# A change to a kernel

A Trainium2 kernel in Tile. Each change is traced through the code before it is run; then its result is given, and at the end why.

## The inputs

From the reference program:

~~~python
D_MODEL = 1024
BATCH = 1
SEQ = 512
DEPTH = 2
CTX_LEN = 256
GRID_W = 64
HEAD_DIM = 64
MIX_DIM = D_MODEL
NORM_EPS = 1e-6
RWKV_HEADS = D_MODEL // 4 // HEAD_DIM
RWKV_DIM = RWKV_HEADS * HEAD_DIM
RWKV_W_LORA = 64
RWKV_A_LORA = 64
RWKV_G_LORA = 128
RWKV_COLS = 3 * RWKV_DIM + 2 * RWKV_W_LORA + 2 * RWKV_A_LORA + RWKV_G_LORA
RWKV_GN_EPS = 64e-5
MLA_HEADS = D_MODEL // 2 // HEAD_DIM
MLA_NOPE = 64
MLA_ROPE = 32
MLA_V = HEAD_DIM
MLA_QK = MLA_NOPE + MLA_ROPE
MLA_Q_RANK = D_MODEL // 2
MLA_KV_RANK = D_MODEL // 4
MLA_DIM = MLA_HEADS * MLA_V
MLA_COLS = MLA_Q_RANK + MLA_KV_RANK + MLA_ROPE
Q_BLOCK = 128
ROPE_BASE = 10000.0
MLSTM_HEADS = D_MODEL // 4 // HEAD_DIM
MLSTM_QK = HEAD_DIM // 2
MLSTM_V = HEAD_DIM
MLSTM_DIM = MLSTM_HEADS * MLSTM_V
MLSTM_CHUNK = 64
GATE_SOFTCAP = 15.0
MLSTM_COLS = 2 * MLSTM_HEADS * MLSTM_QK + 2 * MLSTM_DIM + 4 * MLSTM_HEADS
IN_COLS = RWKV_COLS + MLA_COLS + MLSTM_COLS
FFN_HIDDEN = -(-8 * D_MODEL // (3 * 256)) * 256
~~~

The reference program's inputs, by name, type and shape:

~~~text
x: float32 [1, 512, 1024]
c: float32 [1, 1024]
ctx: float32 [1, 256, 1024]
c_ctx: float32 [1024]
mod_w: float32 [2, 1024, 6144]
mod_b: float32 [2, 6144]
norm1_g: float32 [2, 1024]
norm2_g: float32 [2, 1024]
w_in: float32 [2, 1024, 2736]
w_out: float32 [2, 1024, 1024]
ffn_w_in: float32 [2, 1024, 5632]
ffn_w_out: float32 [2, 2816, 1024]
rwkv_mu: float32 [2, 1152]
rwkv_w0: float32 [2, 2, 256]
rwkv_w2: float32 [2, 2, 64, 256]
rwkv_a0: float32 [2, 2, 256]
rwkv_a2: float32 [2, 2, 64, 256]
rwkv_g2: float32 [2, 128, 256]
rwkv_k_k: float32 [2, 256]
rwkv_k_a: float32 [2, 256]
rwkv_r_k: float32 [2, 4, 64]
rwkv_ln_g: float32 [2, 256]
rwkv_ln_b: float32 [2, 256]
mla_q_norm_g: float32 [2, 512]
mla_w_uq: float32 [2, 512, 768]
mla_kv_norm_g: float32 [2, 256]
mla_w_ukv: float32 [2, 256, 1024]
mla_q_qknorm_g: float32 [2, 96]
mla_k_qknorm_g: float32 [2, 96]
mlstm_conv_w: float32 [2, 3, 256]
mlstm_conv_b: float32 [2, 256]
mlstm_i_b: float32 [2, 2, 4]
mlstm_f_b: float32 [2, 2, 4]
mlstm_norm_g: float32 [2, 256]
~~~

## The kernel

This version passes the check below. Parts that the changes do not touch are left out, as marked.

~~~python
import math
from contextlib import ExitStack
import numpy as np
import concourse.bass as bass
import concourse.tile as tile
from concourse import mybir
from concourse._compat import with_exitstack
F32 = mybir.dt.float32
F32R = mybir.dt.float32r
I32 = mybir.dt.int32
AF = mybir.ActivationFunctionType
ALU = mybir.AluOpType
AX = mybir.AxisListType
PSUM = bass.MemoryType.PSUM
DRAM = bass.MemoryType.DRAM
P = 128
D = 1024
KD = D // P
TL, TC = 512, 256
T = TL + TC
NT = T // P
DEPTH = 2
FH = 2816
KF = FH // P
PARTS = (8, 7, 7)
EPS = 1e-6
GN_EPS = 64e-5
CDEC = 0.5 * math.exp(-0.5)
QK_SCALE = 96.0 ** -0.5
MAGIC = float(0x5F3759DF)
N_IN = 22
COLS = {}
# ... lines 33 to 38 left out
N_COL = _n
MOD_PE = [m for k in range(5) for m in (k, KD + k)]
MOD_DVE = [(0, m) for m in range(48) if m not in MOD_PE] + [(1, m) for m in range(48)]
FIRST = (0, 1, 2, 5, 3, 6, 4, 7)
def constants():
# ... lines 44 to 59 left out
    c["c_maskn"] = np.tile(-0.5 * (s > t), (2, 1)).astype(f)
    lev = [(s // l == t // l) & (s % l < l // 2) & (t % l >= l // 2) for l in (32, 64)]
    c["c_lev"] = np.tile(np.stack(lev, 1), (2, 1, 1)).astype(f)
    c["c_id16"] = np.tile(np.eye(16, dtype=f)[None], (P, 1, 1))
# ... lines 64 to 66 left out
    c["c_r64"] = np.tile((np.arange(256) % 64 != 0).astype(f), (P, 1))
# ... lines 68 to 77 left out
def pack(inp):
# ... lines 79 to 81 left out
    def cm(w, width=P):
        *b, K, M = w.shape
        w = w.reshape(*b, K // P, P, M // width, width)
        n = len(b)
        return np.ascontiguousarray(w.transpose(*range(n), n + 2, n + 1, n, n + 3))
    def km(w):
        *b, K, M = w.shape
        n = len(b)
        return np.ascontiguousarray(w.reshape(*b, K // P, P, M).transpose(*range(n), n + 1, n, n + 2))
# ... lines 91 to 102 left out
    def heads(v, axis):
        s = v.shape
        v = v.reshape(*s[:axis], 2, 2, 64, *s[axis + 1:])
        return np.swapaxes(v, axis, axis + 1).reshape(s)
    wo = a["w_out"]
    o["w_out"] = cm(np.concatenate([heads(wo[:, :256], 1), wo[:, 256:]], 1))
    fi = cm(a["ffn_w_in"])
    o["ffn_in"] = np.ascontiguousarray(np.stack([fi[:, :KF], fi[:, KF:]], 2))
# ... lines 111 to 134 left out
def trunk(ctx, tc, I, out, dbg=None):
    nc = tc.nc
    pe, ve, ac, gp, sp = nc.tensor, nc.vector, nc.scalar, nc.gpsimd, nc.sync
    cst = ctx.enter_context(tc.tile_pool(name="cst", bufs=1))
    wp = ctx.enter_context(tc.tile_pool(name="wp", bufs=2))
    hp = ctx.enter_context(tc.tile_pool(name="hp", bufs=8))
    sm = ctx.enter_context(tc.tile_pool(name="sm", bufs=2))
    dr = ctx.enter_context(tc.tile_pool(name="dr", bufs=1, space=DRAM))
    def dump(name, ap):
        if dbg is not None and name in dbg:
            gp.dma_start(out=dbg[name], in_=ap)
    def const(name, pool=None):
        t = (pool or cst).tile(list(I[name].shape), F32, name=name, tag=name, bufs=1)
        sp.dma_start(out=t, in_=I[name])
        return t
# ... lines 150 to 156 left out
    one128 = cst.tile([P, P], F32, name="one128")
    gp.memset(one128, 1.0)
    idr = cst.tile([P, P], F32R, name="idr")
    ac.activation(idr, ident, AF.Copy)
    def col(l, name, j=0, n=1):
        a = COLS[name][0] + j
        return cols[:, l, a:a + n]
    def rsqrt(dst, src, w, tag):
        t = sm.tile([P, 24], F32, name="nwt" + tag, bufs=1)[:, :w]
        ve.tensor_scalar(dst.bitcast(I32), src.bitcast(I32), 1, None, ALU.logical_shift_right)
        ve.tensor_scalar(dst.bitcast(I32), dst.bitcast(I32), -1.0, MAGIC, ALU.mult, ALU.add)
        for _ in range(3):
            ve.tensor_tensor(t, dst, dst, ALU.mult)
            ve.scalar_tensor_tensor(t, t, -0.5, src, ALU.mult, ALU.mult)
            i = ve.scalar_tensor_tensor(dst, t, 1.5, dst, ALU.add, ALU.mult)
        return i
    def split(hi, lo, src, en=ve):
        ac.activation(hi, src, AF.Copy)
        return en.tensor_tensor(lo, src, hi.bitcast(F32), ALU.subtract)
    def weight(src, k, m):
        raw = wp.tile([P, 1024], F32, name="wr", bufs=2)[:, :k * m].rearrange("p (k m) -> p k m", m=m)
        hi = wp.tile([P, 1024], F32R, name="wh", bufs=2)[:, :k * m].rearrange("p (k m) -> p k m", m=m)
        lo = wp.tile([P, 1024], F32R, name="wl", bufs=2)[:, :k * m].rearrange("p (k m) -> p k m", m=m)
        sp.dma_start(out=raw, in_=src)
        split(hi, lo, raw)
        return hi, lo
    def pages(n, order=None):
        t = {k: hp.tile([P, 2, T], F32R, name="hpage") for k in order or range(n)}
        return [(t[k][:, 0], t[k][:, 1]) for k in range(n)]
    def mm3(o, a, b, start, stop):
        pe.matmul(o, a[0], b[0], start=start, stop=False)
        pe.matmul(o, a[0], b[1], start=False, stop=False)
        pe.matmul(o, a[1], b[0], start=False, stop=stop)
    KORD = (0, 1, 6, 7, 2, 3, 4, 5)
    def spans(nt):
        return ((0, TL), (TL, nt)) if nt > TL else ((0, nt),)
    def gemm(pool, parts, act, ranges, order=None):
        kl = [(h, lo, j, k0 + j) for h, lo, k0 in parts for j in order or range(h.shape[1])]
        for a, b in ranges:
            ps = pool.tile([P, 512], F32, name="gm")[:, :b - a]
            for i, (h, lo, j, k) in enumerate(kl):
                for n, (x, y) in enumerate(((h, 0), (h, 1), (lo, 0))):
                    pe.matmul(ps, x[:, j], act[k][y][:, a:b], start=(i == 0 and n == 0),
                              stop=(i == len(kl) - 1 and n == 2))
            yield ps, a, b
    sc = cst.tile([P, KD, 2], F32, name="sc")
# ... lines 203 to 205 left out
    mods = [cst.tile([P, 48, 2], F32, name=f"mod{l}") for l in range(DEPTH)]
    gains = [cst.tile([P, 2, KD, 2], F32, name=f"gain{l}") for l in range(DEPTH)]
    def mod_pe(k, wk, bufs, pool):
        ps = pool.tile([P, 512], F32, name="mps")[:, :4].rearrange("p (m s) -> p m s", s=2)
        for i in range(2):
            w = wk.tile([P, KD, P], F32, name="wm", bufs=bufs)
            sp.dma_start(out=w, in_=I["mod_p"][2 * k + i])
            for j in range(KD):
                mm = pe.matmul(ps[:, i], w[:, j], sc[:, j], start=(j == 0), stop=(j == KD - 1))
        m = slice(k, k + KD + 1, KD)
        ve.tensor_tensor(mods[0][:, m], ps, modb[:, 0, m].unsqueeze(2).to_broadcast([P, 2, 2]), ALU.add)
        gain(0, 0, k, k + 1)
        return mm
    def silu_rows(wk):
        cb = wk.tile([P, 2, D], F32, name="cB", bufs=1)
        t = wk.tile([P, 2, D], F32, name="cT2", bufs=1)
        sp.dma_start(out=cb, in_=I["cB"])
        ac.activation(t, cb, AF.Tanh, scale=0.5)
        for s in range(2):
            ve.scalar_tensor_tensor(cb[:, s], t[:, s], 1.0, cb[:, s], ALU.add, ALU.mult)
        return cb, t
    def mod_dve(l, m, cb, t, wk, bufs):
        w = wk.tile([P, D], F32, name="wm", bufs=bufs)
        md = sp.dma_start(out=w, in_=I["mod_d"][MOD_DVE.index((l, m))])
        for s in ((1, 0) if l == 0 or m < 16 else (0,)):
            ve.tensor_tensor_reduce(out=t[:, s], in0=w, in1=cb[:, s], scale=0.5, scalar=modb[:, l, m:m + 1],
                                    op0=ALU.mult, op1=ALU.add, accum_out=mods[l][:, m, s:s + 1])
        return md
    def gain(l, which, a=0, b=KD):
        n = 1 if l == DEPTH - 1 and which == 1 else 2
        s = mods[l][:, 24 * which + 8 + a:24 * which + 8 + b, :n]
        g = col(l, ("g1", "g2")[which], a, b - a).unsqueeze(2).to_broadcast([P, b - a, n])
        ve.scalar_tensor_tensor(gains[l][:, which, a:b, :n], s, 1.0, g, ALU.add, ALU.mult)
    def norm_stat(acc, X, k, a, b, tmp, en):
        if k == 0:
            ac.activation(acc[:, a:b], X[:, k, a:b], AF.Square)
        else:
            sq = tmp.tile([P, 512], F32, name="sq")[:, :b - a]
            ac.activation(sq, X[:, k, a:b], AF.Square)
            en.tensor_tensor(acc[:, a:b], acc[:, a:b], sq, ALU.add)
    def norm_scale(acc, rng, pm):
        a0 = rng[0][0]
        w = (rng[-1][1] - a0) // P
        ss = pm.tile([P, 512], F32, name="ss", bufs=1)
        for n in range(w):
            pe.matmul(ss[:, n:n + 1], acc[:, a0 + n * P:a0 + n * P + P], ones1, start=True, stop=True)
        rs = sm.tile([P, 8], F32, name="rs")[:, :w]
        ms = sm.tile([P, 8], F32, name="ms")[:, :w]
        ve.tensor_scalar(ms, ss[:, :w], 1.0 / D, EPS, ALU.mult, ALU.add)
        i = rsqrt(rs, ms, w, "n")
        out = []
        for a, b in rng:
            bc = pm.tile([P, 512], F32, name="psm")[:, :b - a]
            for n in range((b - a) // P):
                r = rs[:, (a - a0) // P + n:(a - a0) // P + n + 1]
                pe.matmul(bc[:, n * P:(n + 1) * P], r.to_broadcast([P, P]), ident, start=True, stop=True)
            out.append((bc, a, b))
        return out, i
    def norm_page(l, which, X, h, bc, k, a, b, tmp):
        s = int(a >= TL)
        u = tmp.tile([P, 512], F32, name="hu", bufs=3)[:, :b - a]
        ve.tensor_tensor(u, X[:, k, a:b], bc, ALU.mult)
        ac.activation(u, u, AF.Identity, bias=mods[l][:, 24 * which + k, s:s + 1],
                      scale=gains[l][:, which, k, s:s + 1])
        split(h[k][0][:, a:b], h[k][1][:, a:b], u, (ve, gp)[k % 2])
    zs = [dr.tile([N_IN - 8, P, T], F32, name=f"zs{l}") for l in range(DEPTH)]
    ktd = dr.tile([8, 96, T], F32, name="ktd")
    qtd = dr.tile([8, 96, T], F32, name="qtd")
    xs = dr.tile([P, KD, TL], F32, name="xs")
    def in_weight(l, m):
        return [(*weight(I["w_in"][l, m], KD, P), 0)]
    def pads(z):
        for i in (0, 513, 770):
            gp.memset(z[:, i:i + 1], 0.0)
    def shift(t, z, u, c, n):
        e = 769 if n > TL else 512
        ve.tensor_tensor(u[:, :e], z[:, 0:e], z[:, 2:e + 2], ALU.add)
        for a, b in ((0, TL), (TL, n)):
            if b > a:
                o = a + (a > 0)
                i = ve.scalar_tensor_tensor(t[:, a:b], u[:, o:o + b - a], c, t[:, a:b], ALU.mult, ALU.add)
        return i
    ORDER = ((4, 5, 0, 1, 2, 3), (5, 4, 3, 2, 1, 0))
    WK = [(p, j, slice(64 * j, 64 * j + 64), slice(64 - 64 * j, 128 - 64 * j)) for p in range(2) for j in range(2)]
    def joint(a0, a1):
        return bass.AP(tensor=a0.tensor, offset=a0.offset,
                       ap=[list(a0.ap[0]), [a1.offset - a0.offset, 2]] + [list(x) for x in a0.ap[1:]])
    def rwkv_in(l, ctx_out, h, rp, rq, tp, pm, pc, each):
        nt = T if ctx_out else TL
        der = rp.tile([P, 24], F32, name="der")
# ... lines 296 to 300 left out
        vt, yt = (rp.tile([P, 2, T], F32, name=n) for n in ("vt", "yt"))
        rr, kx, kk = (rq.tile([P, 2, T], F32, name=n) for n in ("rr", "kx", "kk"))
        wa = [q.tile([P, T], F32, name="wa") for q in (rp, rq)]
        vx = tp.tile([P, 2, T], F32, name="vx", bufs=1)
        dst = [rr[:, 0], rr[:, 1], kx[:, 0], kx[:, 1], vx[:, 0], vx[:, 1], *wa]
        for m in (2, 3, 6, 7, 4, 5, 0, 1):
            n = nt if m in (0, 1) else T
            z = tp.tile([P, 772], F32, name="zp")
# ... lines 309 to 314 left out
            u = tp.tile([P, 772], F32, name="zu")
# ... lines 316 to 319 left out
        ssk = pm.tile([P, 512], F32, name="psm")[:, :24].rearrange("p (n h) -> p n h", h=4)
        for p in range(2):
            sq = tp.tile([P, 772], F32, name="zu")
# ... lines 323 to 325 left out
        ks = rp.tile([P, 24], F32, name="ks")
        kr = rp.tile([P, 24], F32, name="kr")
        ve.tensor_scalar(ks, ssk.rearrange("p n h -> p (n h)"), 1e-24, None, ALU.max)
        rsqrt(kr, ks, 24, "r")
        krr = tp.tile([P, 772], F32, name="zu")[:4, :T]
        for a, b in ((0, 4), (4, 6)):
            pk = pm.tile([P, 512], F32, name="psm")
# ... lines 333 to 335 left out
        for p in range(2):
            for a, b in ((0, 512), (512, T)):
                bc = pm.tile([P, 512], F32, name="psm")[:, :b - a]
# ... lines 339 to 341 left out
        for n in range(NT):
            ps = pm.tile([P, 512], F32, name="psm")
# ... lines 344 to 347 left out
        bs = rp.tile([P, NT, 4], F32, name="bs")
        psb = pm.tile([P, 512], F32, name="psm")[:, :24].rearrange("p (n h) -> p n h", h=4)
        for p in range(2):
            rk = tp.tile([P, 772], F32, name="zu")
# ... lines 352 to 357 left out
    def rwkv_scan(l, ctx_out, data, wk, pm, pc):
        rr, kx, kk, vt, yt, wa, bs, der = data
        hw = wk.tile([P, 8], F32, name="hw", bufs=1)
        ve.tensor_scalar(hw, cols[:, l, COLS["w0"][0]:COLS["a0"][1]], 0.5, None, ALU.mult)
        lora = wk.tile([P, 2, 256], F32, name="lora", bufs=1)
# ... lines 363 to 365 left out
        S = wk.tile([P, 2, 2, 64], F32, name="st")
        gp.memset(S, 0.0)
        flat = lambda ap: ap.rearrange("p a b -> p (a b)")
        el = lambda: wk.tile([P, 2, 2, P], F32, name="el", bufs=4)
        q64 = lambda n, **k: wk.tile([P, 2, 2, 2, 64], F32, name=n, **k)
        f8 = lambda t: t[:, :, :, :, :].rearrange("p d a c b -> p (d a c) b")
        flat8 = lambda t: t[:, :, :, :, :].rearrange("p d a c b -> p (d a c b)")
        ps512 = lambda: pm.tile([P, 512], F32, name="psm")
        v8 = lambda t: t.rearrange("p (q b) -> p q b", b=64)
        b8 = lambda m: m.unsqueeze(1).to_broadcast([P, 8, 64])
        def prep(nd, has_y):
            tok = [slice(n * P, (n + 1) * P) for n in nd]
            both = lambda t: joint(t[:, :, tok[0]], t[:, :, tok[1]])
            def lowrank(i):
                t = el()
                ps = [ps512()[:, :256].rearrange("p (a t) -> p a t", a=2) for d in range(2)]
                for p in range(2):
                    for d in range(2):
                        hr = slice(64 * d, 64 * d + 64)
                        pe.matmul(ps[d][:, p], lora[hr, i, p * P:(p + 1) * P], wa[i][hr, tok[d]], start=True, stop=True)
                for d in range(2):
                    for p in range(2):
                        c = 4 * i + 2 * d + p
                        ac.activation(t[:, d, p], ps[d][:, p], AF.Tanh, scale=0.5, bias=hw[:, c:c + 1])
                return t
# ... lines 391 to 397 left out
            ex = wk.tile([P, 2, 2, 2, 65], F32, name="ex", bufs=1)
# ... lines 399 to 404 left out
            wl = wk.tile([P, 2, 2, 2], F32, name="wl", bufs=2)
# ... lines 406 to 416 left out
            pr = wk.tile([P, 2, 2, 2, 2, 64], F32, name="pr")
            kb = wk.tile([P, 2, 2, 2, 2, 64], F32, name="kb", bufs=1)
# ... lines 419 to 438 left out
            U = q64("ntr")
            ve.tensor_tensor(f8(U), pnv, b8(maskn), ALU.mult)
            nq = 2 if has_y else 1
            av = wk.tile([P, 2, 2, 2, 2, 64], F32, name="av", bufs=1)
            ar = wk.tile([P, 2, 2, 2, 2, 64], F32, name="ar")
# ... lines 444 to 457 left out
            kt = wk.tile([P, 2, 2, 2, 2, 64], F32, name="kt")
# ... lines 459 to 466 left out
            vu = wk.tile([P, 2, 2, 2, 2, 64], F32, name="vu")
# ... lines 468 to 479 left out
            tb = lambda: wk.tile([P, 16, 2, 16], F32, name="tb")
# ... lines 481 to 484 left out
            N = wk.tile([P, 16, 16], F32, name="nb", bufs=1)
            X = wk.tile([P, 16, 16], F32, name="xb", bufs=1)
# ... lines 487 to 491 left out
            tm = wk.tile([P, 512], F32, name="iz", bufs=1)
# ... lines 493 to 498 left out
            W = wk.tile([P, 8, 8], F32, name="wb", bufs=1)
# ... lines 500 to 505 left out
            MT, M = q64("imt"), q64("im")
# ... lines 507 to 511 left out
            def each(x, y):
                o = pm.tile([P, 512], F32, name="inv")
                for q, (d, p, c) in enumerate(dpc):
                    a, b = (x, y) if not isinstance(x, tuple) else (x[d], y[d])
                    for j in range(2):
                        hr = slice(64 * j, 64 * j + 64)
                        pe.matmul(v8(o)[hr, q], a[hr, d, p, c], b[hr, d, p, c], start=True, stop=True)
                return o
            pz = each(U, M)
            Z = q64("iz", bufs=1)
# ... lines 522 to 527 left out
            Z = q64("iz", bufs=1)
# ... lines 529 to 535 left out
        def scan(nd, has_y, pr, ar, kt, vu, x1, mf, wl):
# ... lines 537 to 540 left out
            for e in range(2):
                cd = (e, 1 - e)
                pA = pc.tile([P, 2, 2, 2, 64], F32, name="pA")
                pB = pc.tile([P, 2, 2, 2, 64], F32, name="pB")
                for d, p, j, hr in dpj:
                    pe.matmul(pA[hr, 0, d, p], pr[hr, d, p, cd[d], 0], S[hr, d, p], start=True, stop=True)
                xsb = wk.tile([P, 2, 2, 64], F32, name="xsb", bufs=1)
# ... lines 548 to 555 left out
                S2 = wk.tile([P, 2, 2, 64], F32, name="st")
# ... lines 557 to 570 left out
                S = S2
        for i in range(NT):
            nd = (ORDER[0][i], ORDER[1][i])
            has_y = ctx_out or nd[0] < 4
            scan(nd, has_y, *prep(nd, has_y))
    def rwkv_post(l, ctx_out, data, y, wk, pm):
        rr, kx, kk, vt, yt, wa, bs, der = data
        nn = (T if ctx_out else TL) // P
        g2 = wk.tile([P, 256], F32, name="g2", bufs=1)
        sp.dma_start(out=g2, in_=I["g2"][l])
        n_ = nn * P
        z = wk.tile([P, 772], F32, name="gz", bufs=1)
# ... lines 583 to 590 left out
        u = wk.tile([P, 772], F32, name="gu", bufs=1)
# ... lines 592 to 595 left out
        half = lambda: wk.tile([P, 256], F32, name="ph", bufs=3)
        st = wk.tile([P, 3, NT, 4], F32, name="pst", bufs=1)
# ... lines 598 to 609 left out
        for n in range(nn):
# ... lines 611 to 617 left out
            py = pm.tile([P, 512], F32, name="psm")
            pgt = pm.tile([P, 512], F32, name="psm")
# ... lines 620 to 632 left out
    LAT_ONLY = (8, 9, 10, 11, 12, 16, 20, 21)
    def in_rest(l, ctx_out, h, krt, wk, pool):
        for m in (15, 13, 14, 9, 10, 11, 12, 16, 17, 18, 19, 20, 21, 8):
            n = TL if (not ctx_out and m in LAT_ONLY) else T
            for ps, a, b in gemm(pool, in_weight(l, m), h, spans(n)):
                z = wk.tile([P, 512], F32, name="ze", bufs=1)[:, :b - a]
                ac.activation(z, ps, AF.Copy)
                if m > 15 or m < 15:
                    sp.dma_start(out=zs[l][m - 8, :, a:b], in_=z)
                    continue
                pt = pool.tile([P, 512], F32, name="gm")[:, :(b - a) // P * 48].rearrange("p (n c) -> p n c", c=48)
# ... lines 644 to 646 left out
    def page(wk, l, m, n, tag, **kw):
        t = wk.tile([P, 772], F32, name=tag, **kw)[:, :n]
        sp.dma_start(out=t, in_=zs[l][m - 8, :, :n])
        return t
    def mla_up(l, ctx_out, wk, pm, krt):
        nq = T if ctx_out else TL
        qkg, rope = const("qkg", wk), const("c_rope", wk)
        def latent(tiles, gname, n, tag):
            ss = pm.tile([P, 512], F32, name="ss", bufs=1)[:, :8]
            nn, K = n // P, len(tiles)
            parts = pages(K)
            for j, m in enumerate(tiles):
                z = page(wk, l, m, n, "lz")
                sq = wk.tile([P, 772], F32, name="lz")[:, :n]
# ... lines 661 to 668 left out
            ms = wk.tile([P, 8], F32, name="ms")[:, :nn]
            rs = wk.tile([P, 8], F32, name=f"rs{tag}", bufs=1)[:, :nn]
# ... lines 671 to 673 left out
        def up(act, wt, n, M):
            ps = pm.tile([P, 512], F32, name="up")[:, :M]
            for k in range(len(act)):
                mm3(ps, [x[:, n * P:(n + 1) * P] for x in act[k]], wt[k], k == 0, k == len(act) - 1)
            return ps
        def up_weight(name, K, a, b):
            wt = []
            for k in range(0, K, 2):
                hi, lo = weight(I[name][l, :, k:k + 2, a:b], 2, b - a)
                wt += [(hi[:, i], lo[:, i]) for i in range(2)]
            return wt
        rt = wk.tile([P, 2, 4, 64], F32, name="rt", bufs=1)
# ... lines 686 to 691 left out
        def rotate(dst, src, i, n, H):
            if n >= 4:
                ve.tensor_tensor(dst, src, rows[:, l, 32 * i:32 * i + 32].unsqueeze(1).to_broadcast([P, H, 32]),
                                 ALU.mult)
                return
            b = wk.tile([P, 4, 32], F32, name="rb")
            for a in range(2):
                ve.tensor_tensor(b[:, :H, 16 * a:16 * a + 16], src[:, :, 16 - 16 * a:32 - 16 * a],
                                 rt[:, i, n, 32 + 16 * a:48 + 16 * a].unsqueeze(1).to_broadcast([P, H, 16]), ALU.mult)
            ve.tensor_tensor(dst, src, rt[:, i, n, 0:32].unsqueeze(1).to_broadcast([P, H, 32]), ALU.mult)
            ve.tensor_tensor(dst, dst, b[:, :H], ALU.add)
        def by_channel(src, H, dst, n, h0):
            for a in range(0, H, 4):
                ps = pm.tile([P, 512], F32, name="bc")
                for h in range(4):
                    pe.transpose(ps[:96, h * P:(h + 1) * P], src[:, a + h], ident)
                t = wk.tile([96, 4, P], F32, name="stg", bufs=3)
                ac.activation(t, ps[:96, :512].rearrange("p (h b) -> p h b", b=P), AF.Copy)
                sp.dma_start(out=dst[h0 + a:h0 + a + 4, :, n * P:(n + 1) * P].rearrange("h c t -> c h t"), in_=t)
        kn_ = lambda: wk.tile([P, 8, 96], F32, name="kn", bufs=4)
        sq_ = lambda: wk.tile([P, 512], F32, name="ksq")
        ckv, rkv = latent((13, 14), "kvn", T, "kv")
        kr2 = wk.tile([P, NT, 32], F32, name="kr2", bufs=1)
        ks = wk.tile([P, NT], F32, name="ks1", bufs=1)
# ... lines 716 to 722 left out
        for n in range(NT):
            ps = up(ckv, wt, n, 512)
            st = wk.tile([P, 2, 8], F32, name="qst")
# ... lines 726 to 736 left out
        V = [[hp.tile([P, 2, T], F32R, name="hpage")[:, :, :].rearrange("p a (n b) -> p (a n) b", b=256)
# ... lines 738 to 747 left out
        for a in range(2):
            wt = up_weight("uq", 4, 384 * a, 384 * a + 384)
            for n in range(nq // P):
                ps = up(cq, wt, n, 384)
                st = wk.tile([P, 2, 8], F32, name="qst")
# ... lines 753 to 760 left out
                qr = wk.tile([P, 4, 32], F32, name="qr")
# ... lines 762 to 765 left out
    def mla_attend(l, ctx_out, y, V, wk, pm):
        nq = T if ctx_out else TL
        psum = lambda: pm.tile([P, 512], F32, name="mx")
        qkg = const("qkg", wk)
        def load(h):
            r = []
            for src, i, n in ((ktd, 1, T), (qtd, 0, nq)):
                t = wk.tile([96, T], F32, name="kq", bufs=2)[:, :n]
                sp.dma_start(out=t, in_=src[h, :, :n])
                hi, lo = (wk.tile([97, T], F32R, name=f"k{i}{j}")[:, :n] for j in range(2))
# ... lines 776 to 782 left out
        def maxima(kq, q0, q1, k0):
            kh, kl, qh, ql = kq
            mx = wk.tile([P, 4, 2], F32, name="mx")
            mr = wk.tile([P, 4], F32R, name="mr")
# ... lines 787 to 800 left out
        def attend(h, kq, q0, q1, k0):
            kh, kl, qh, ql = kq
            w, qs = (q1 - q0) * P, slice(q0 * P, q1 * P)
            po = pm.tile([P, 512], F32, name="po", bufs=1)
            acc = wk.tile([P, 512], F32, name="acc")
            kts = range(k0 // P, NT)
            for kt in kts:
                ks = slice(kt * P, (kt + 1) * P)
                ps = pm.tile([P, 512], F32, name="st")[:, :w]
# ... lines 810 to 812 left out
                e = acc if kt == kts[0] else wk.tile([P, 512], F32, name="pe", bufs=3)
                ac.activation(e[:, :w], ps, AF.Exp, scale=QK_SCALE)
                th = wk.tile([P, 512], F32R, name="pth")
                tl = wk.tile([P, 512], F32R, name="ptl")
# ... lines 817 to 826 left out
            r = wk.tile([P, 512], F32, name="rden", bufs=1)
# ... lines 828 to 835 left out
        def run(g):
            if g is not None:
                next(g, None)
# ... lines 839 to 842 left out
        for i, (h, *rg) in enumerate(jobs):
# ... lines 844 to 850 left out
            for _ in attend(h, kq[h], *rg):
                run(nxt)
            for _ in nxt or ():
                pass
    def gates(l, krt, Q, wk, pool):
        psum = lambda: pool.tile([P, 512], F32, name="gm")
        room = [wk.tile([P, 512], F32, name="el", bufs=4) for _ in range(3)]
        used = [0, 0, 0]
        def small(i, *s):
            n = math.prod(s)
            t = room[i][:, used[i]:used[i] + n]
            used[i] += n
            if len(s) == 1:
                return t
            names = "abcd"[:len(s)]
            return t.rearrange(f"p ({' '.join(names)}) -> p {' '.join(names)}", **dict(zip(names, s)))
# ... lines 867 to 870 left out
        G = small(0, NT, 2, 8)
# ... lines 872 to 888 left out
        R = NT * 8
# ... lines 890 to 898 left out
        row = sm.tile([1, 3 * R], F32, name="grow", bufs=1)
# ... lines 900 to 906 left out
        mi = sm.tile([P, 1], F32, name="gmi", bufs=1)[:R]
# ... lines 908 to 925 left out
    def mlstm(l, ctx_out, y, wk, pm, Q):
        nt = T if ctx_out else TL
        tri, qsel = const("c_tri", wk), const("c_qsel", wk)
        cwh = wk.tile([P, 8], F32, name="cwh", bufs=1)
        qk = []
        for j in range(2):
            n = nt if j == 0 else T
            z = wk.tile([P, 772], F32, name="mz", bufs=3)
# ... lines 934 to 939 left out
            t = wk.tile([P, 772], F32, name="mz", bufs=3)
# ... lines 941 to 948 left out
            o = wk.tile([P, T], F32, name=f"mqk{j}", bufs=1)
# ... lines 950 to 955 left out
        kt = wk.tile([P, NT, P], F32, name="mkt", bufs=1)
        va = wk.tile([P, NT, 4, 65], F32, name="mva", bufs=1)
        gp.memset(va[:, :, :, 64:65], 1.0)
        vz = [page(wk, l, 18 + j, T, "mz", bufs=3) for j in range(2)]
        for n in range(NT):
            ps = pm.tile([P, 512], F32, name="psm")
# ... lines 962 to 966 left out
        hs = wk.tile([P, NT, 256], F32, name="hs", bufs=1)
        seen = set()
        C = []
        for d in range(2):
            c = wk.tile([P, 4, 65], F32, name=f"C{d}", bufs=1)
            gp.memset(c, 0.0)
            C.append(c)
        def chunk(d, i, n):
            has_y = ctx_out or n < 4
            tok = slice(n * P, (n + 1) * P)
            c4 = slice(4 * d, 4 * d + 4)
            pbn = pm.tile([P, 512], F32, name="psm")
            pb = pbn[:, :P]
            sb = wk.tile([P, 4, 32], F32, name="sb", bufs=1)
            gp.tensor_copy(sb, Q[:, 2, i, c4].unsqueeze(2).to_broadcast([P, 4, 32]))
            pe.matmul(pb, sb[:, :, :].rearrange("p h b -> p (h b)"), ident, start=True, stop=True)
            end = P - 1 if d == 0 else 0
            so = wk.tile([P, 1], F32, name="so")
            ve.tensor_copy(so, pb[:, end:end + 1])
            if has_y:
                qd = wk.tile([P, P], F32, name="qd")
                ve.tensor_tensor(qd, q[:, tok], pb, ALU.mult)
                pss = pm.tile([P, 512], F32, name="psm")
                pbg = pm.tile([P, 512], F32, name="psm")
                qz = wk.tile([P, 4, P], F32, name="m4", bufs=3)
                gp.tensor_tensor(qz, q[:, tok].unsqueeze(1).to_broadcast([P, 4, P]),
                                 qsel[:, :].unsqueeze(2).to_broadcast([P, 4, P]), ALU.mult)
                pe.matmul(pss, k[:, tok], qz[:, :, :].rearrange("p h t -> p (h t)"), start=True, stop=True)
                for h in range(4):
                    cl = slice(h * P, (h + 1) * P)
                    pe.matmul(pbg[:, cl], Q[:, 0, i, 4 * d + h:4 * d + h + 1].to_broadcast([P, P]), ident,
                              start=True, stop=True)
                s = wk.tile([P, 4, P], F32, name="m4", bufs=3)
                ve.tensor_tensor(s, pss.rearrange("p (h t) -> p h t", t=P),
                                 tri[:, d].unsqueeze(1).to_broadcast([P, 4, P]), ALU.mult)
                x = wk.tile([P, 4, P], F32, name="m4", bufs=3)
                for h in range(4):
                    ve.tensor_scalar(x[:, h], pbg[:, h * P:(h + 1) * P], Q[:, 1, i, 4 * d + h:4 * d + h + 1], 0.0,
                                     ALU.add, ALU.min)
                ac.activation(x, x, AF.Exp)
                ve.tensor_tensor(x, x, s, ALU.mult)
                pn = pbn[:, P:P + 260].rearrange("p (h b) -> p h b", b=65)
                pe.matmul(pn.rearrange("p h b -> p (h b)"), qd, C[d][:, :, :].rearrange("p h b -> p (h b)"),
                          start=True, stop=False)
                for h in range(4):
                    pe.matmul(pn[:, h], x[:, h], va[:, n, h], start=False, stop=(h == 3))
                r = wk.tile([P, 4, 1], F32, name="mr")
                ve.scalar_tensor_tensor(r, pn[:, :, 64:65], -1.0, Q[:, 4, i, c4].unsqueeze(2), ALU.mult, ALU.max)
                ve.tensor_tensor(r, r, pn[:, :, 64:65], ALU.max)
                ve.reciprocal(r, r)
                hv = hs[:, n].rearrange("p (h b) -> p h b", b=64)
                rb = r.to_broadcast([P, 4, 64])
                if n in seen:
                    t = wk.tile([P, 4, 64], F32, name="m1")
                    ve.tensor_tensor(t, pn[:, :, 0:64], rb, ALU.mult)
                    gp.tensor_tensor(hv, hv, t, ALU.add)
                else:
                    seen.add(n)
                    ve.tensor_tensor(hv, pn[:, :, 0:64], rb, ALU.mult)
            if i == NT - 1:
                return
            kd = wk.tile([P, 4, 32], F32, name="kd4", bufs=1)
            gp.tensor_tensor(kd, kt[:, n].rearrange("p (h b) -> p h b", b=32),
                             Q[:, 3, i, c4].unsqueeze(2).to_broadcast([P, 4, 32]), ALU.mult)
            pc = pm.tile([P, 512], F32, name="psm")[:, :260].rearrange("p (h b) -> p h b", b=65)
            pe.matmul(pc.rearrange("p h b -> p (h b)"), kd[:, :, :].rearrange("p h b -> p (h b)"),
                      va[:, n].rearrange("p h b -> p (h b)"), start=True, stop=True)
            cl = wk.tile([P, 4, 65], F32, name="cl", bufs=1)
            ve.tensor_tensor(cl, pc, qsel[:, :].unsqueeze(2).to_broadcast([P, 4, 65]), ALU.mult)
            ve.scalar_tensor_tensor(C[d], C[d], so, cl, ALU.mult, ALU.add)
        for i in range(NT):
            for d in range(2):
                chunk(d, i, ORDER[d][i])
        nn = nt // P
        st = wk.tile([P, 2, 24], F32, name="mst", bufs=1)
        ng = wk.tile([P, 2], F32, name="ng", bufs=1)
        ve.tensor_scalar(ng, col(l, "mn", 0, 2), 0.5, None, ALU.mult)
        so = []
        for j in range(2):
            z = page(wk, l, 20 + j, nt, "mz", bufs=3)
            ac.activation(z[:, :nt], z[:, :nt], AF.Tanh, scale=0.5)
            ve.tensor_scalar(z[:, :nt], z[:, :nt], 1.0, ng[:, j:j + 1], ALU.add, ALU.mult)
            so.append(z)
        for n in range(nn):
            sq = wk.tile([P, 256], F32, name="m1")
            ac.activation(sq, hs[:, n], AF.Square)
            ve.tensor_reduce(st[:, 0, 4 * n:4 * n + 4], sq[:, :].rearrange("p (h b) -> p h b", b=64), AX.X, ALU.add)
        w = 4 * nn
        ve.tensor_scalar(st[:, 0, :w], st[:, 0, :w], 1.0 / 64, EPS, ALU.mult, ALU.add)
        rsqrt(st[:, 1, :w], st[:, 0, :w], w, "m")
        for n in range(nn):
            hv = hs[:, n].rearrange("p (h b) -> p h b", b=64)
            ve.tensor_tensor(hv, hv, st[:, 1, 4 * n:4 * n + 4].unsqueeze(2).to_broadcast([P, 4, 64]), ALU.mult)
            ps = pm.tile([P, 512], F32, name="psm")
            for j in range(2):
                pe.transpose(ps[:, j * P:(j + 1) * P], hs[:, n, j * P:(j + 1) * P], ident)
            tok = slice(n * P, (n + 1) * P)
            for j in range(2):
                ve.tensor_tensor(y[:, 6 + j, tok], ps[:, j * P:(j + 1) * P], so[j][:, tok], ALU.mult)
    def residual(l, which, X, m, ps, a, b):
        s = int(a >= TL)
        return ve.scalar_tensor_tensor(X[:, m, a:b], ps, mods[l][:, 24 * which + 16 + m, s:s + 1], X[:, m, a:b],
                                       ALU.mult, ALU.add)
    def xload(X, l):
        for k in range(KD):
            if l == 0:
                sp.dma_start(out=X[:, k], in_=I["xT"][:, k])
            else:
                sp.dma_start(out=X[:, k, :TL], in_=xs[:, k])
    def pool(name, bufs=2, side="left", space=None):
        kw = {"space": space} if space is not None else {"side": side}
        return tc.tile_pool(name=name, bufs=bufs, **kw)
    def behind(marks):
        st = ExitStack()
        for i in marks:
            st.enter_context(tc.issue_after(i.ins))
        return st
    early = ExitStack()
    xm = early.enter_context(pool("xm"))
    with pool("x0") as xp, pool("p0", 2, space=PSUM) as pm:
        X = xp.tile([P, KD, T], F32, name="X", bufs=1)
        acc = xp.tile([P, T], F32, name="acc", bufs=1)
        h = pages(KD, FIRST)
        for k in FIRST[:2]:
            mod_pe(k, xp, 12, pm)
        cb, t = silu_rows(xm)
        xload(X, 0)
        rows = const("rows")
        kbs = const("c_kb")
        r64 = const("c_r64")
        mask = const("c_mask")
        maskn = const("c_maskn")
        lev = const("c_lev")
        id16 = const("c_id16")
        pmk = const("c_pmk")
        hrow = const("c_hrow")
        for k in range(KD):
            for a, b in spans(T):
                norm_stat(acc, X, k, a, b, xp, ve)
        bcs, i = norm_scale(acc, spans(T), pm)
        for k in FIRST:
            if k >= 5:
                with tc.issue_after(i.ins):
                    for m in (k, KD + k):
                        md = mod_dve(0, m, cb, t, xp, 12)
                gain(0, 0, k, k + 1)
            elif k >= 2:
                mm = mod_pe(k, xp, 12, pm)
            for bc, a, b in bcs:
                norm_page(0, 0, X, h, bc, k, a, b, xp)
    marks = (md, mm)
    todo = [(0, m) for m in range(16, 48)] + [(1, m) for m in range(48)]
    def mod_some(n, wk, bufs, ins):
        with tc.issue_after(ins.ins):
            for _ in range(min(n, len(todo))):
                mod_dve(*todo.pop(0), cb, t, wk, bufs)
    for l in range(DEPTH):
        ctx_out = l < DEPTH - 1
        nt = T if ctx_out else TL
        krt = sm.tile([P, NT, 48], F32, name="krt", bufs=1)
        Q = sm.tile([P, 5, NT, 8], F32, name="Q", bufs=1)
        rstack, mstack = ExitStack(), ExitStack()
        rp = rstack.enter_context(pool(f"rp{l}", 1, "right"))
        with pool(f"pm{l}", 2, space=PSUM) as pm, pool(f"pc{l}", 1, space=PSUM) as pc, \
                pool(f"pt{l}", 2, space=PSUM) as pgm, pool(f"rq{l}", 1, "right") as rq:
            with pool(f"tp{l}") as tp, behind(marks if l == 0 else ()):
                data = rwkv_in(l, ctx_out, h, rp, rq, tp, pm, pgm, lambda i: mod_some(2 if l == 0 else 0, xm, 4, i))
            early.close()
            with pool(f"rg{l}") as wk:
                rwkv_scan(l, ctx_out, data, wk, pm, pc)
                in_rest(l, ctx_out, h, krt, wk, pgm)
                gates(l, krt, Q, wk, pgm)
        y = mstack.enter_context(pool(f"y{l}", 1)).tile([P, KD, T], F32, name="y")
        with ExitStack() as st:
            psb = st.enter_context(pool(f"pb{l}", 3, space=PSUM))
            wm = st.enter_context(pool(f"ml{l}"))
            with pool(f"po{l}", 2, "right") as wk:
                rwkv_post(l, ctx_out, data, y, wk, psb)
            rstack.close()
            mlstm(l, ctx_out, y, wm, psb, Q)
            with pool(f"mu{l}") as wk, pool(f"pu{l}", 2, space=PSUM) as pm:
                V = mla_up(l, ctx_out, wk, pm, krt)
            with pool(f"ma{l}") as wk, pool(f"pa{l}", 2, space=PSUM) as pm:
                mla_attend(l, ctx_out, y, V, wk, pm)
        dump(f"y{l}", y[:, :, :nt])
        with ExitStack() as st:
            xp = st.enter_context(pool(f"x{l + 1}", 1, "right"))
            X = xp.tile([P, KD, T], F32, name="X")
            xload(X, l)
            tmp = st.enter_context(pool(f"ft{l}", 2, "right"))
            pgm = st.enter_context(pool(f"pf{l}", 4, space=PSUM))
            pm = st.enter_context(pool(f"ps{l}", 2, space=PSUM))
            if l == 0:
                cb, t = silu_rows(tmp)
            yh = pages(KD, KORD)
            for k in KORD:
                split(yh[k][0][:, :nt], yh[k][1][:, :nt], y[:, k, :nt])
            mstack.close()
            fp = st.enter_context(pool(f"f{l}", 2, "right"))
            def add(which, get, act, order, each, after=None):
                if after is not None:
                    rng = spans(nt) if nt > TL else ((0, 256), (256, 512))
                    acc = tmp.tile([P, T], F32, name="acc", bufs=1)
                    last = KD - 2
                else:
                    last = KD
                for m in range(last):
                    for ps, a, b in gemm(pgm, get(m), act, spans(nt), order):
                        i = residual(l, which, X, m, ps, a, b)
                        if after is not None:
                            norm_stat(acc, X, m, a, b, tmp, gp)
                    each(m, i)
                if after is None:
                    return
                tail = [(m, get(m)) for m in range(last, KD)]
                gain(*after)
                hn = None
                for a, b in rng:
                    for m, w in tail:
                        for ps, _, _ in gemm(pgm, w, act, ((a, b),), order):
                            residual(l, which, X, m, ps, a, b)
                            norm_stat(acc, X, m, a, b, tmp, ve)
                    if hn is None:
                        hn = pages(KD)
                    bc = norm_scale(acc, ((a, b),), pm)[0][0][0]
                    for k in range(KD):
                        norm_page(*after, X, hn, bc, k, a, b, tmp)
                return hn
            h = add(0, lambda m: [(*weight(I["w_out"][l, m], KD, P), 0)], yh, KORD, lambda m, i: mod_some((1 + (m < 2)) if l == 0 else 0, tmp, 3, i), (l, 1))
            dump(f"xm{l}", X[:, :, :nt])
            k0 = 0
            for part, size in enumerate(PARTS):
                hid = []
                for j in range(k0, k0 + size):
                    wg = [(*weight(I["ffn_in"][l, j, 0], KD, P), 0)]
                    wu = [(*weight(I["ffn_in"][l, j, 1], KD, P), 0)]
                    hh = fp.tile([P, 2, T], F32R, name="hid", bufs=PARTS[0])
                    for (pgt, a, b), (pup, _, _) in zip(gemm(pgm, wg, h, spans(nt)), gemm(pgm, wu, h, spans(nt))):
                        t2 = fp.tile([P, 512], F32, name="ft")[:, :b - a]
                        ac.activation(t2, pgt, AF.Tanh, scale=0.5)
                        ve.scalar_tensor_tensor(t2, t2, 1.0, pgt, ALU.add, ALU.mult)
                        ve.scalar_tensor_tensor(t2, t2, 0.5, pup, ALU.mult, ALU.mult)
                        hl = split(hh[:, 0, a:b], hh[:, 1, a:b], t2)
                    hid.append((hh[:, 0], hh[:, 1]))
                    mod_some(2, tmp, 3, hl)
                def done(m, ins):
                    if l == DEPTH - 1 and part == len(PARTS) - 1:
                        sp.dma_start(out=out[:, m], in_=X[:, m, :TL])
                    elif part < 2:
                        mod_some(1, tmp, 3, ins)
                last = part == len(PARTS) - 1 and l + 1 < DEPTH
                if last:
                    mod_some(len(todo), tmp, 3, hl)
                h2 = add(1, lambda m: [(*weight(I["ffn_out"][l, m, :, k0:k0 + size], size, P), 0)], hid, None, done,
                         (l + 1, 0) if last else None)
                k0 += size
            h = h2
            dump(f"x{l}", X[:, :, :nt])
            if l + 1 < DEPTH:
                for k in range(KD):
                    sp.dma_start(out=xs[:, k], in_=X[:, k, :TL])
def kernel(**inputs):
    import concourse.bacc as bacc
    from concourse.bass_utils import run_bass_kernel_spmd
    arrays = pack(inputs)
    nc = bacc.Bacc("TRN2", target_bir_lowering=False, num_devices=1)
    ins = {n: nc.dram_tensor(f"in_{n}", a.shape, mybir.dt.from_np(a.dtype), kind="ExternalInput").ap()
           for n, a in arrays.items()}
    out = nc.dram_tensor("out_0", (P, KD, TL), F32, kind="ExternalOutput").ap()
    with tile.TileContext(nc, schedule_with_timeline_sim=True) as tc:
        trunk(tc, ins, out)
    r = run_bass_kernel_spmd(nc, [{f"in_{n}": a for n, a in arrays.items()}], core_ids=[0])
    o = r.results[0]["out_0"]
    return np.ascontiguousarray(o.transpose(1, 0, 2).reshape(D, TL).T).reshape(1, TL, D)
~~~

## The check

Each version is built for the chip and then run in the instruction-level simulator with its race detector on. The run must end, and the outputs must be finite and agree with the reference within bounds. A version can fail by a data race, a semaphore race, a deadlock, NaN or inf, wrong values, a read of memory that it has not written, or a refusal by the build. The simulator fills memory that was never written with NaN and refuses most reads of bytes that still belong to an earlier tile. Tile gives a tile its slot at its first write; tiles of one tag take their slots in the order in which the code first writes them, while other ready work may be reordered; a deadlock over slots is found when the kernel is built.

## Change 1, to the kernel above

~~~diff
--- before.py
+++ after.py
@@ -1167,7 +1167,7 @@
                 if after is not None:
                     rng = spans(nt) if nt > TL else ((0, 256), (256, 512))
                     acc = tmp.tile([P, T], F32, name="acc", bufs=1)
-                    last = KD - 2
+                    last = KD - 4
                 else:
                     last = KD
                 for m in range(last):
@@ -1178,21 +1178,24 @@
                     each(m, i)
                 if after is None:
                     return
-                tail = [(m, get(m)) for m in range(last, KD)]
                 gain(*after)
-                hn = None
+                hn, tail = None, [(m, None) for m in range(last, KD)]
                 for a, b in rng:
+                    held = []
                     for m, w in tail:
+                        w = w or get(m)
+                        held.insert(0, (m, w if m >= KD - 2 else None))
                         for ps, _, _ in gemm(pgm, w, act, ((a, b),), order):
                             residual(l, which, X, m, ps, a, b)
                             norm_stat(acc, X, m, a, b, tmp, ve)
+                    tail = held
                     if hn is None:
                         hn = pages(KD)
                     bc = norm_scale(acc, ((a, b),), pm)[0][0][0]
                     for k in range(KD):
                         norm_page(*after, X, hn, bc, k, a, b, tmp)
                 return hn
-            h = add(0, lambda m: [(*weight(I["w_out"][l, m], KD, P), 0)], yh, KORD, lambda m, i: mod_some((1 + (m < 2)) if l == 0 else 0, tmp, 3, i), (l, 1))
+            h = add(0, lambda m: [(*weight(I["w_out"][l, m], KD, P), 0)], yh, KORD, lambda m, i: mod_some(2 if l == 0 else 0, tmp, 3, i), (l, 1))
             dump(f"xm{l}", X[:, :, :nt])
             k0 = 0
             for part, size in enumerate(PARTS):
~~~

### Trace

1. The diff, in order.
- `last = KD - 4`: with `after` set, the first loop covers m = 0..3 and the tail covers m = 4..7.
- `tail` holds `(m, None)`; the early `get(m)` calls go. Tags touched: `wr`, `wh`, `wl` (2 slots each).
- The inner loop adds `held`, `w = w or get(m)` and `held.insert(0, ...)`, then `tail = held`. Touched: `gm` (4 banks), `X`, `acc`, `sq`.
- The lambda of `add(0, ...)` now gives `mod_some(2 ...)` per m.

2. List by hand. Range 1: m=4 gives `(4,None)`, m=5 puts `(5,None)` in front, m=6 `(6,w6)`, m=7 `(7,w7)`. So `held = [(7,w7),(6,w6),(5,None),(4,None)]`. Range 2 runs 7, 6, 5, 4, each once. `rng` has two entries in both cases: (0,512),(512,768) for nt=768, and (0,256),(256,512) for nt=512. `w` is a nonempty list, so `or` keeps it and tests no tile. The loop iterates the old list, not `held`.

3. Does a held weight outlive its slot? Load order is w4, w5, w6, w7, w5', w4'. w6 takes a slot after w4's gemm in range 1, and w7 after w5's. In range 2, gemms 7 and 6 read w7 and w6 before `get(5)` and `get(4)`. w5' needs one release and w4' a second; both readers come earlier in the code. At most two are live. `norm_scale` and `norm_page` call no `weight`.

4. Could the reload deadlock with the pages? `hn = pages(KD)` takes `hpage` slots at the first `split` of range 1. In `add(0)` the 8 slots belong to `yh`, still read by range 2's gemms. Those gemms now need w5' and w4', whose `split` runs `ac.activation` and `ve.tensor_tensor` on the engines that `norm_page` uses. If engines kept code order, ACT would wait on `yh`, whose release needs w5' from ACT. But a page write without a slot is not ready, and other ready work may be scheduled ahead. The w5' chain is a DMA into `wr`, a `split`, and slots freed by gemms 7 and 6; none depends on `hn`.

5. Other slots in that stretch. Four range 2 gemms take four `gm` banks, freed by range 1's residuals and norm-independent. Range 1 can stall with three `hu` tiles and one `psm` bank held; range 2's `bc` has the second `psm`. `ss` (1 slot) is freed by `ms`, and `rs` has two slots. `sq` tiles are freed by their adds. After gemm m=4 all `yh` pages release and `hn` proceeds. No cycle appears. In the `add(1)` use, `act` is `hid` in `fp`, and `h` was last read by the FFN gemms, so the case is looser.

6. Sums. `norm_stat` with k=0 initialises all of `acc` in the first loop; 1..3 add on `gp`, 4..7 on `ve`, over each range once. Tile orders gp against ve on `acc`. Range 2's reversed order changes only rounding. `residual` touches each (m, range) once, before `norm_scale` of that range. No page of `X` is normalised without its update.

7. Modulation counts. Before: 2+2+1+1+1+1 = 8 over six m. Now: 2·4 = 8. All are written before `gain(0,1)` reads columns 32..39. How many columns `rwkv_in` pops lies partly in omitted lines, but the total at `gain` is equal. For `residual` at m, earlier pops were 0,2,4,5,6,7,8,8 and are now 0,2,4,6,8,8,8,8: never fewer. In `add(1)` with `after` set, part is 2 and l is 0, so `done` does nothing; skipping m=4,5 loses nothing. The final output DMAs use `after=None`, where all 8 m still run.

8. Closures and shapes. `get` for `ffn_out` reads `k0` and `size` inside `add`, before `k0 += size`; the reload slices the same 7 blocks, 7·128 = 896 of 1024 columns. `w_out` fills 1024. `gemm` with `order` KORD indexes 8 blocks. PSUM stays 4 `gm` + 1 `ss` + 2 `psm` = 7 of 8 banks. Each gemm group starts on its own bank with `start=True`, which by the Trainium skill's PSUM page clears the written bits of the bank on the quadrants it writes. No SBUF tag grows.

9. Forecast. The riskiest new access is the w5'/w4' reload while `hn` waits on `yh`. It closes through `held.insert(0, ...)`, which spends w7 and w6 first, and through the scheduler passing over unready page writes. The remaining risk is a scheduling stall at build. Values and modulation reads keep their order. A pass is expected.

Verdict before the run: it passes the check (chance of passing: 86 in 100).

### Result

The version passed the check.

## Why change 1 passed

A near version read memory that it had not written, or went out of bounds:

~~~text
RuntimeError: Attempt to read data for sbuf tensor mod0_87 (id: 14) accessed memory that's partially uninitialized
~~~

From that version to this one:

~~~diff
--- before.py
+++ after.py
@@ -1196,5 +1196,5 @@
                         norm_page(*after, X, hn, bc, k, a, b, tmp)
                 return hn
-            h = add(0, lambda m: [(*weight(I["w_out"][l, m], KD, P), 0)], yh, KORD, lambda m, i: mod_some((1 + (m < 2)) if l == 0 else 0, tmp, 3, i), (l, 1))
+            h = add(0, lambda m: [(*weight(I["w_out"][l, m], KD, P), 0)], yh, KORD, lambda m, i: mod_some(2 if l == 0 else 0, tmp, 3, i), (l, 1))
             dump(f"xm{l}", X[:, :, :nt])
             k0 = 0
~~~

`gain(*after)` with `(0, 1)` reads `mods[0]` columns 24 + 8 to 24 + 15, that is 32 to 39. `todo` starts at `(0, 16)`, so 24 entries must be popped by then. The loop in `rwkv_in` has eight trips. If `each` is called once per trip (those lines are left out), it pops 16 and leaves columns 32 to 39 to `add(0, ...)`. Only m = 0 to 3 now call `each(m, i)` before `gain`, because `last = KD - 4`. The constant 2 gives 2·4 = 8 pops, the same as 2+2+1+1+1+1 before the change.

The near version kept `(1 + (m < 2))` with four trips: 2+2+1+1 = 6. On the count above, columns 38 and 39 were unwritten when `gain` read them. The message names a `mod0` tensor as partially uninitialized. It does not name the columns or the reader, so `gain` is the likely reader. The deciding rule comes from the code and the message: every column that `gain(0, 1)` reads must have been popped from `todo` in earlier code.

The held weights are the other risk. `held.insert(0, ...)` makes range 2 use w7 and w6 before w5 and w4 are reloaded, so the two slots suffice.

On a chip. No chip run of this version is shown, and a pass in the simulator leaves that open.

The trace in hindsight. Step 7 decided it: it recounted the pops, 8 before and 8 now, and tied them to columns 32 to 39. Step 7 took the pops inside `rwkv_in` as unchanged, since the lines are left out. Step 4 leaned on the scheduler passing over page writes that have no slot; the build and the pass settle that doubt about a deadlock for this schedule.

To carry over. When a change shortens a loop whose callback pops queued work, recount the pops up to the first reader of that work's results, and check that they still cover every column it reads.
